# A change to a kernel

A Trainium2 kernel in raw Bass. Each change is traced through the code before it is run; then its result is given, and at the end why.

## The inputs

From the reference program:

~~~python
D_MODEL = 2048
BATCH = 1
SEQ = 256
DEPTH = 2
CHUNK = 64
NORM_EPS = 1e-6
MLSTM_HEADS = 4
MLSTM_DQK = 128
MLSTM_DV = 256
GATE_SOFTCAP = 15.0
RET_HEADS = 4
RET_DK = 256
RET_DV = 256
ROPE_BASE = 10000.0
GDN_QK_HEADS = 16
GDN_V_HEADS = 32
GDN_DK = 128
GDN_DV = 128
CONV_WIDTH = 4
D_FF = -(-8 * D_MODEL // (3 * 256)) * 256
MLSTM_QK_W = MLSTM_HEADS * MLSTM_DQK
MLSTM_V_W = MLSTM_HEADS * MLSTM_DV
RET_QK_W = RET_HEADS * RET_DK
RET_V_W = RET_HEADS * RET_DV
L0_SPLITS = [MLSTM_QK_W, MLSTM_QK_W, MLSTM_V_W, MLSTM_V_W, 2 * MLSTM_HEADS,
             RET_QK_W, RET_QK_W, RET_V_W, RET_V_W]
L0_IN_W = sum(L0_SPLITS)
L0_MIX_W = MLSTM_V_W + RET_V_W
GDN_QK_W = GDN_QK_HEADS * GDN_DK
GDN_V_W = GDN_V_HEADS * GDN_DV
GDN_CONV_C = 2 * GDN_QK_W + GDN_V_W
L1_SPLITS = [GDN_CONV_C, GDN_V_W, GDN_V_HEADS, GDN_V_HEADS]
L1_IN_W = sum(L1_SPLITS)
kernel_name = 'hybrid_mlstm_retention_gdn_trunk'
_drawn_inputs = setup_inputs
def setup_inputs(seed: int = 0) -> dict:
    key = jax.random.key(seed)
    ks = jax.random.split(key, 32)
    f32 = jnp.float32
    def dense(k, fan_in, fan_out):
        return jax.random.normal(k, (fan_in, fan_out), f32) * (fan_in ** -0.5)
    def gain(k, n):
        return 1.0 + 0.02 * jax.random.normal(k, (n,), f32)
    x = jax.random.normal(ks[0], (BATCH, SEQ, D_MODEL), f32)
    positions = jnp.broadcast_to(jnp.arange(SEQ, dtype=jnp.int32)[None, :], (BATCH, SEQ))
    i_bias = 0.1 * jax.random.normal(ks[1], (MLSTM_HEADS,), f32)
    f_bias = jnp.linspace(3.0, 6.0, MLSTM_HEADS, dtype=f32) + 0.1 * jax.random.normal(ks[2], (MLSTM_HEADS,), f32)
    dt = jnp.exp(jax.random.uniform(ks[3], (GDN_V_HEADS,), f32, minval=math.log(1e-3), maxval=math.log(1e-1)))
    return {
        'x': x,
        'positions': positions,
        'l0_norm_mix': gain(ks[4], D_MODEL),
        'l0_w_in': dense(ks[5], D_MODEL, L0_IN_W),
        'l0_gate_bias': jnp.concatenate([i_bias, f_bias]),
        'l0_mlstm_norm': gain(ks[6], MLSTM_V_W),
        'l0_w_out': dense(ks[7], L0_MIX_W, D_MODEL),
        'l0_norm_ffn': gain(ks[8], D_MODEL),
        'l0_w_gate': dense(ks[9], D_MODEL, D_FF),
        'l0_w_up': dense(ks[10], D_MODEL, D_FF),
        'l0_w_down': dense(ks[11], D_FF, D_MODEL),
        'l1_norm_mix': gain(ks[12], D_MODEL),
        'l1_w_in': dense(ks[13], D_MODEL, L1_IN_W),
        'l1_conv_w': jax.random.normal(ks[14], (CONV_WIDTH, GDN_CONV_C), f32) * (CONV_WIDTH ** -0.5),
        'l1_a_log': jnp.log(jax.random.uniform(ks[15], (GDN_V_HEADS,), f32, minval=1.0, maxval=16.0)),
        'l1_dt_bias': dt + jnp.log(-jnp.expm1(-dt)),
        'l1_gdn_norm': gain(ks[16], GDN_DV),
        'l1_w_out': dense(ks[17], GDN_V_W, D_MODEL),
        'l1_norm_ffn': gain(ks[18], D_MODEL),
        'l1_w_gate': dense(ks[19], D_MODEL, D_FF),
        'l1_w_up': dense(ks[20], D_MODEL, D_FF),
        'l1_w_down': dense(ks[21], D_FF, D_MODEL),
        'final_norm': gain(ks[22], D_MODEL),
    }
def setup_inputs(seed=0):
    import zlib
    import numpy as np
    out = dict(_drawn_inputs(seed))
    spreads = {}
    factors = {'l0_mlstm_norm': 6.029,
     'l0_norm_ffn': 3.506,
     'l1_norm_mix': 3.893,
     'l1_gdn_norm': 6.219,
     'l1_norm_ffn': 14.561,
     'final_norm': 8.017}
    for name, (base, spread) in spreads.items():
        noise = np.random.default_rng([zlib.crc32(name.encode()), seed]).standard_normal(out[name].shape)
        drawn = base * np.exp(spread * noise) if base else spread * noise
        out[name] = __import__('jax').numpy.asarray(drawn.astype(out[name].dtype))
    for name, factor in factors.items():
        out[name] = (out[name] * factor).astype(out[name].dtype)
    return out
~~~

## The kernel

This version passes the check below. Parts that the changes do not touch are left out, as marked.

~~~python
from contextlib import ExitStack
import numpy as np
import concourse.bass as bass
from concourse import mybir
F32 = mybir.dt.float32
F32R = mybir.dt.float32r
I32 = mybir.dt.int32
ALU = mybir.AluOpType
ACT = mybir.ActivationFunctionType
AX = mybir.AxisListType
P = 128
SEQ, D = 256, 2048
M = SEQ // P
# ... lines 14 to 16 left out
NB = 512
EPS = 1e-6
SLOTS = 4
MH, MDQK, MDV = 4, 128, 256
RH, RD = 4, 256
# ... lines 22 to 24 left out
LEAF = 32
# ... lines 26 to 31 left out
QR, KR, QM, KM, VR, VM, OM, GR, L0W = 0, 1024, 2048, 2560, 3072, 4096, 5120, 6144, 7168
# ... lines 33 to 37 left out
CONST_PARTS = [("ident", 128), ("upto", 128), ("after", 128), ("ones", 128), ("neg", 384),
               ("low_up", 256), ("decay", RH * 256), ("freq", 128),
# ... lines 40 to 46 left out
def shape_constants():
# ... lines 48 to 65 left out
    for h in range(RH):
# ... lines 67 to 71 left out
PHASES = [("l0a", KT // 2, 4), ("l0b", KT // 2, 2), ("l0c", KT // 2, 8), ("out0", KT // 2, 4), ("gu0", KT // 2, 2 * FF // NB),
          ("dn0", FKT // 2, 4), ("l1", KT // 2, 24), ("out1", KT, 4),
          ("gu1", KT // 2, 2 * FF // NB), ("dn1", FKT // 2, 4)]
UNIT0, BLOCK0, UPB = {}, {}, {}
_u = _b = 0
for _name, _upb, _nb in PHASES:
    UNIT0[_name], BLOCK0[_name], UPB[_name] = _u, _b, _upb
# ... lines 79 to 97 stand in the diff
Z_GATED = [146, 149, 164, 167, 173, 181, 189]
GDN_GATE_STEPS = ["raw", "exp", "log1p", "sums", "sums_exp", "neg"]
GATE_AT = {s: i + 1 for i, s in enumerate(GDN_GATE_STEPS)}
ROUND_AT = [20, 57, 94, 131]
ROUND_SLOTS = 43
DECAYS_AT = lambda r, c: (-2, 0)[c] if r == 0 else (-6, -5)[c]
K, V0, Q, V1 = range(4)
# ... lines 105 to 118 left out
def build(nc, A, out):
    with ExitStack() as ctx:
        def sb(name, shape, dt=F32):
            return ctx.enter_context(nc.sbuf_tensor(name, shape, dt))
        def sem(name):
            return ctx.enter_context(nc.semaphore(name))
# ... lines 125 to 145 left out
        def at(offset, shape, dt=F32):
# ... lines 147 to 150 left out
            return nc.alloc_sbuf_tensor_at(f"arena{next(names)}", shape, dt, offset=arena0 + offset)
        KB = 1024
# ... lines 153 to 155 left out
        pr = at(0, [P, M, L0W])
        mixT_hi = at(56 * KB, [P, KT, SEQ], F32R)
        mixT_lo = at(72 * KB, [P, KT, SEQ], F32R)
        rot = at(56 * KB, [P, RH, 2, P])
        rot_a = at(60 * KB, [P, RH, P])
        rot_b = at(62 * KB, [P, RH, P])
        qmT = at(56 * KB, [P, MH, SEQ])
        kmT = at(60 * KB, [P, MH, SEQ])
        qrT = at(64 * KB, [P, 2 * RH, SEQ])
        krT = at(72 * KB, [P, 2 * RH, SEQ])
        cs = at(80 * KB, [P, 2, M, P])
        ang = at(82 * KB, [P, 2, M, P])
        d_rows = at(80 * KB, [P, 6, P])
# ... lines 169 to 172 left out
        mnorm = at(87 * KB + 512, [P, MH * MDV])
# ... lines 174 to 184 left out
        lam, EA, T = (at(48 * KB, [P, M, HV, P]) for _ in range(3))
        ET = at(56 * KB, [P, M, HV, P])
        A_ = at(64 * KB, [P, M, HV, P])
        k_tail, qs = (at(64 * KB, [P, HV, P]) for _ in range(2))
# ... lines 189 to 217 left out
        aux4 = [aux[i // 2][:, (i % 2) * NB:(i % 2 + 1) * NB] for i in range(4)]
# ... lines 219 to 234 left out
        gw_in = sem("gw_in")
        gw_hi_done = sem("gw_hi_done")
        gw_lo_done = sem("gw_lo_done")
        gw_used = sem("gw_used")
        gates_out = sem("gates_out")
        gates_tr = sem("gates_tr")
        ft_ready = sem("ft_ready")
# ... lines 242 to 247 stand in the diff
        conv_sum = sem("conv_sum")
        conv_silu = sem("conv_silu")
        tok_tr = sem("tok_tr")
        tok_copy = sem("tok_copy")
        lam_set = sem("lam_set")
        d_psum = sem("d_psum")
        d_exp = sem("d_exp")
# ... lines 255 to 279 left out
        gated = sem("gated")
        o_tr = sem("o_tr")
        o_hi = sem("o_hi")
        o_lo = sem("o_lo")
        epi_step = sem("epi_step")
        l1_const = sem("l1_const")
        out_done = sem("out_done")
# ... lines 287 to 294 stand in the diff
                if DECAYS_AT(r, 0) <= u - ROUND_AT[r] < ROUND_SLOTS:
                    gdn(r, u - ROUND_AT[r])
        tokens = lambda c: slice(c * P, (c + 1) * P)
        head = lambda h: slice(h * P, (h + 1) * P)
        flat = lambda t: t.rearrange("p a b -> p (a b)")
        quarter = lambda b: slice(b * LEAF, (b + 1) * LEAF)
        small = lambda slot, a, n: gate_t[:, slot, a:a + n]
# ... lines 302 to 306 left out
        def _(sp):
            def unit(w, u, j, col):
                sp.wait_ge(lo_done, u - (SLOTS - 1))
                sp.dma_start(wraw[:, j % SLOTS, :].rearrange("p (k n) -> p k n", k=2),
                             col_block(w, col)[:, 2 * j:2 * j + 2, :]).then_inc(raw_in[j % SLOTS], 16)
            def first_units(w, col, n):
                for j in range(n):
                    sp.dma_start(wraw[:, j, :].rearrange("p (k n) -> p k n", k=2),
                                 col_block(w, col)[:, 2 * j:2 * j + 2, :]).then_inc(raw_in[j], 16)
            def phase(name, n_body, lo, hi, cols, tiles=range(64)):
                upb = UPB[name]
                with sp.Fori(lo, hi) as i:
                    for b, (wt, col) in enumerate(cols(i)):
                        for j in range(upb):
# ... lines 321 to 323 left out
                            sp.dma_start(wraw[:, s, :].rearrange("p (k n) -> p k n", k=2),
                                         col_block(wt, col)[:, tiles[2 * j]:tiles[2 * j] + 2, :]).then_inc(raw_in[s], 16)
            def gate_columns(w, col, layer):
                sp.dma_start(gw_raw[layer][:].rearrange("p (k n) -> p k n", k=KT),
                             w.rearrange("(k p) n -> p k n", p=P)[:, :, col:col + GW[layer]]).then_inc(gw_in, 16)
# ... lines 329 to 340 left out
            sp.dma_start(mnorm[:], A["l0_mlstm_norm"].rearrange("(a n) -> a n", a=1).to_broadcast([P, MH * MDV])
                         ).then_inc(consts_in, 16)
            gate_columns(w0, L0_GATES, 0)
            for j in range(SLOTS, 2 * UPB["l0a"]):
                unit(w0, j, j % UPB["l0a"], L0_COLS[j // UPB["l0a"]])
            phase("l0a", 2, 1, 2, lambda i: [(w0, i * 2 * NB + L0_COLS[b]) for b in range(2)])
            phase("l0b", 2, 0, 1, lambda i: [(w0, i * 2 * NB + L0_COLS[4 + b]) for b in range(2)])
            for n in range(4):
                for b in range(2):
                    for j in range(UPB["l0c"]):
                        unit(w0, UNIT0["l0c"] + (2 * n + b) * UPB["l0c"] + j, j, L0_COLS[6 + 2 * n + b])
# ... lines 352 to 356 left out
            for b, col in enumerate(l1_cols):
# ... lines 358 to 365 left out
                for j in range(UPB["l1"]):
                    unit(w1, UNIT0["l1"] + b * UPB["l1"] + j, j, col)
# ... lines 368 to 380 left out
        def _(pool):
# ... lines 382 to 388 left out
                    nc.gpsimd.tensor_tensor(lam[:, c], C["after"].unsqueeze(1).to_broadcast([P, HV, P]),
                                            of_round(1, r, c).unsqueeze(2).to_broadcast([P, HV, P]), ALU.mult
                                            ).then_inc(lam_set, 1)
# ... lines 392 to 422 left out
        def _(pe):
            def hi_products(pair, k, hi, lo, slot, kk, first):
                wh = whi[:, slot, kk * NB:(kk + 1) * NB]
                for m in range(M):
                    tok = slice(m * P, (m + 1) * P)
                    nc.tensor.matmul(pair[m], hi[:, k, tok], wh, start=first, stop=False)
# ... lines 429 to 434 left out
            def gemm_block(name, base_u, base_b, hi, lo, slot0, parity, midway=None, fresh=False, between=None, tiles=range(64)):
                upb = UPB[name]
# ... lines 437 to 452 left out
            def gate_products(layer):
                pe.wait_ge(gw_lo_done, layer + 1)
                w = GW[layer]
                o = aux4[2][0:w, 0:SEQ]
# ... lines 457 to 462 left out
            def gate_transposes(layer):
                pe.wait_ge(gates_out, layer + 1)
                w = GW[layer]
                for m in range(M):
                    mm = nc.tensor.transpose(aux4[2 + m][:, 0:w], gates_T[layer][0:w, m * P:(m + 1) * P], ident[0:w, 0:w])
# ... lines 468 to 474 left out
            def body(name, i, n_body, hi, lo, midways, fresh=(), between=None, tiles=range(64)):
                for b in range(n_body):
                    upb = UPB[name]
                    gemm_block(name, i * (n_body * upb) + (UNIT0[name] + b * upb),
                               i * (n_body // 2) + (BLOCK0[name] + b) // 2, hi, lo, b * upb, b % 2,
                               midways[b], b in fresh, between, tiles)
            xs_tile = lambda m, t: xs[:, m, t * P:(t + 1) * P]
            prod_tile = lambda m, t: prod[:, m, t * P:(t + 1) * P]
            def residual_phase(name, hi, lo, transposed, tiles=range(64), last_f=None, between=None):
                done = 4 * (NORM_OF[name] - 1)
                def xt(i, b):
                    def f():
                        pe.wait_ge(acc_read[1 - b], i + (BLOCK0[name] // 2 + b))
                        pe.wait_ge(xlo_done, i * 2 + (done + b + 3))
                        transposes(xs_tile, aux[0], 4).then_inc(xt_ready, 1)
                    return f if transposed else None
                body(name, 0, 2, hi, lo, [last_f, xt(0, 1)], between=between, tiles=tiles)
                with pe.Fori(1, 2) as i:
                    body(name, i, 2, hi, lo, [xt(i, 0), xt(i, 1)], tiles=tiles)
                if transposed:
                    pe.wait_ge(xlo_done, done + 4 + 3)
# ... lines 496 to 503 left out
            def ffn(name, after, n0):
# ... lines 505 to 511 left out
                body(name, 0, 2, hT_hi, hT_lo, [None, None], between=last_x_block(after))
                body(name, 1, 2, hT_hi, hT_lo, [tr(1), None])
                with pe.Fori(2, FF // NB) as i:
                    body(name, i, 2, hT_hi, hT_lo, [tr(i), None])
                return tr(FF // NB), lambda w: pe.wait_ge(flo_done, n0 + FF // NB) if w == FKT // 2 - 3 else None
            def l0(name):
                pe.wait_ge(l0_step, L0_AT[name])
# ... lines 519 to 521 left out
            def l0_mixer():
                pe.wait_ge(consts_in, 16 * 4)
                for i in range(2 * M):
                    yield
                    l0(f"rot{i}_mul")
                    for t in range(2 * RH):
                        mm = nc.tensor.transpose(aux[i % 2][:, t * P:(t + 1) * P], rot[:, t // 2, t % 2, :], ident)
                    mm.then_inc(l0_step, 1)
                yield
                yield
                projected(6)
                l0("log1p")
                for dst, col in ((aux[0], QM), (aux[1], KM)):
                    mm = transposes(lambda m, t: pr[:, m, col + t * P:col + (t + 1) * P], dst, MH)
                mm.then_inc(l0_step, 1)
                for h in range(RH):
                    yield
                    l0("m_trc" if h == 0 else f"r{h - 1}_o_copy")
                    for d in range(2):
                        nc.tensor.matmul(aux4[0][:, 0:SEQ], krT[:, 2 * h + d, 0:P], qrT[:, 2 * h + d, :],
                                         start=d == 0, stop=d == 1)
                    for d in range(2):
                        mm = nc.tensor.matmul(aux4[0][:, SEQ:3 * P], krT[:, 2 * h + d, P:], qrT[:, 2 * h + d, P:],
                                              start=d == 0, stop=d == 1)
                    mm.then_inc(l0_step, 1)
                    yield
# ... lines 548 to 562 stand in the diff
                    nc.tensor.matmul(aux4[2][:, P:3 * P], qmT[:, h, P:], kmT[:, h, :], start=True, stop=True
                                     ).then_inc(l0_step, 1)
                    yield
                    l0(f"m{h}_s_prod")
                    for i in range(3):
                        mm = nc.tensor.transpose(aux4[0][:, i * P:(i + 1) * P], d_sb[:, i * P:(i + 1) * P], ident)
                    mm.then_inc(l0_step, 1)
                    yield
# ... lines 571 to 582 stand in the diff
                v = [pr[:, m, col:col + 256] for m in range(M)]
                nc.tensor.matmul(aux4[2][:, 0:256], st[:, 0:P], v[0], start=True, stop=True)
                nc.tensor.matmul(aux4[2][:, 256:512], st[:, P:2 * P], v[0], start=True, stop=False)
                return nc.tensor.matmul(aux4[2][:, 256:512], st[:, 2 * P:3 * P], v[1], start=False, stop=True)
            def gdn_gates():
                pe.wait_ge(gate_step, GATE_AT["log1p"])
                la = gate_t[:, 1, :]
                nc.tensor.matmul(aux4[2][:, 0:64], C["upto"], la, start=True, stop=True)
                nc.tensor.matmul(aux4[3][:, 0:64], C["after"], la, start=True, stop=True).then_inc(gate_step, 1)
            def gdn(r, s):
# ... lines 593 to 602 left out
                def decays(c, to):
# ... lines 604 to 607 left out
                    mm.then_inc(d_psum, 1)
                def decays_turned(c, to):
                    pe.wait_ge(d_exp, D_AT(r, c))
# ... lines 611 to 613 left out
                def products(first, to):
                    for c in range(M):
                        for h in range(HQ):
                            mm = nc.tensor.matmul(to[:, head(HQ * c + h)], qkT[:, 4 + h, tokens(c)], qkT[:, first + h, tokens(c)],
# ... lines 618 to 653 left out
                if s == DECAYS_AT(r, 1):
                    pe.wait_ge(d_exp, D_AT(r, 0))
# ... lines 656 to 660 left out
                if s == 0:
                    if r:
                        pe.wait_ge(end_dve, END_DVE(r - 1, "o1"))
                    pe.wait_ge(d_exp, D_AT(r, 1))
# ... lines 665 to 716 left out
                if s == 33:
# ... lines 718 to 722 left out
                    if r < ROUNDS - 1:
                        pe.wait_ge(d_exp, D_AT(r + 1, 1))
# ... lines 725 to 743 left out
            body("l0a", 0, 2, hT_hi, hT_lo, [None, None], fresh=(0, 1),
                 between=lambda w: pe.wait_ge(xlo_done, 4) if w == 5 else None)
            body("l0a", 1, 2, hT_hi, hT_lo, [None, None])
            gate_products(0)
            mixer = l0_mixer()
            pe.wait_ge(gates_out, 1)
            body("l0b", 0, 2, hT_hi, hT_lo, [None, None], between=lambda w: l0_slots(mixer, w))
            l0("rot3_copy")
            gate_transposes(0)
            body("l0c", 0, 8, hT_hi, hT_lo, [None] * 8, between=lambda w: l0_slots(mixer, w + 16))
            def last_heads(w):
                if w == 3:
                    next(mixer, None)
                if w == 5:
                    l0("mix3_lo")
# ... lines 759 to 782 left out
            body("l1", 0, 24, hT_hi, hT_lo, [None] * 24, between=between_l1)
# ... lines 784 to 792 left out
        def _(act):
            def body(name, i, n_body, hook):
                upb = UPB[name]
                for b in range(n_body):
                    for j in range(upb):
                        w = b * upb + j
                        s = w % SLOTS
                        act.wait_ge(raw_in[s], i * (n_body * upb // SLOTS * 16) + 16 * ((UNIT0[name] + w) // SLOTS + 1))
                        if not (isinstance(i, int) and i * n_body * upb + UNIT0[name] + w < SLOTS):
                            act.wait_ge(unit_used, i * (n_body * upb) + (UNIT0[name] + w - SLOTS + 1))
                        nc.scalar.activation(whi[:, s, :], wraw[:, s, :], ACT.Copy).then_inc(hi_done, 1)
                        hook(i, b, j)
# ... lines 805 to 807 left out
            def gates_copy(layer):
                act.wait_ge(gw_used, layer + 1)
                w = GW[layer]
                nc.scalar.activation(gates_T[layer][0:w, :], aux4[2][0:w, 0:SEQ], ACT.Copy).then_inc(gates_out, 1)
            def copy_out(name, n, parity, dst, func=ACT.Copy):
                act.wait_ge(unit_used, n * UPB[name] + (UNIT0[name] + UPB[name]))
# ... lines 814 to 833 left out
            def residual_phase(name, first_block=lambda j: None):
# ... lines 835 to 843 left out
                body(name, 0, 2, hook)
                with act.Fori(1, 2) as i:
                    body(name, i, 2, hook)
# ... lines 847 to 850 left out
            def ffn(name, after, n0):
# ... lines 852 to 855 left out
                def hook(i, b, j):
                    first = isinstance(i, int) and i == 0
                    if first and b == 0 and j == 3:
                        last_x_block(after)
                    if first and b == 0 and j == 4:
                        root(NORM_OF[after])
                    if b == 1 and j == 3:
                        if not (first and n0 == 0):
                            act.wait_ge(acc_read[1], i + BLOCK0[name] // 2)
                        copy_out(name, i * 2, 0, lambda m: sg[:, m, :], ACT.Silu)
                    if b == 0 and j == 7 and not first:
                        f_hi(i)
                body(name, 0, 2, hook)
                with act.Fori(1, FF // NB) as i:
                    body(name, i, 2, hook)
# ... lines 871 to 877 left out
            def l0(name):
                act.wait_ge(l0_step, L0_AT[name])
            def done(a):
                a.then_inc(l0_step, 1)
            def head_squares(base, h, to):
                for m in range(M):
                    nc.scalar.activation(aux4[1][:, m * 256:(m + 1) * 256], pr[:, m, base + h * 256:base + (h + 1) * 256],
                                         ACT.Square, accum_out=gate_t[:, 9, to + h * 2 + m:to + h * 2 + m + 1])
            def head_rms(at):
                act.drain()
                return nc.scalar.activation(gate_t[:, 9, 8:16], gate_t[:, 9, at:at + 8], ACT.Sqrt, bias=epsc[:, 0:1], scale=1.0 / 256)
# ... lines 889 to 894 stand in the diff
                    dst = (qrT, krT)[i // M]
                    m = i % M
                    done(nc.scalar.activation(dst[:, :, m * P:(m + 1) * P], aux[i % 2][:, :].rearrange("p (a b) -> p a b", b=P), ACT.Copy))
                yield
                g8 = gate_t[:, 0, 0:16]
                l0("gates")
                done(nc.scalar.activation(g8, g8, ACT.Tanh, scale=1.0 / SOFTCAP))
                l0("cap")
                done(nc.scalar.activation(gate_t[:, 2, 0:8], gate_t[:, 2, 0:8], ACT.Exp, scale=-1.0))
                yield
                l0("m_tr")
                nc.scalar.activation(qmT[:, :, :].rearrange("p a b -> p (a b)"), aux[0][:, :], ACT.Copy)
                done(nc.scalar.activation(kmT[:, :, :].rearrange("p a b -> p (a b)"), aux[1][:, :], ACT.Copy))
                for h in range(RH):
                    yield
                    yield
                    l0(f"r{h}_o_psum")
                    done(nc.scalar.activation(pr[:, :, VR + h * RD:VR + (h + 1) * RD], aux4[2].rearrange("p (m n) -> p m n", m=M), ACT.Copy))
                    act.drain()
                    head_squares(VR, h, 24)
                for h in range(MH):
                    yield
                    l0(f"m{h}_d_max")
                    if h:
                        act.drain()
                        head_squares(VM, h - 1, 16)
                    nc.scalar.activation(p_sb[:, 0:P], d_sb[:, 0:P], ACT.Exp, bias=gate_t[:, 5, 0:1])
                    nc.scalar.activation(p_sb[:, P:3 * P], d_sb[:, P:3 * P], ACT.Exp, bias=gate_t[:, 5, 1:2])
                    done(nc.scalar.activation(gate_t[:, 5, 2:4], gate_t[:, 5, 0:2], ACT.Exp))
                    yield
# ... lines 925 to 936 stand in the diff
                        l0("mix1_lo")
                        done(head_rms(24))
                    yield
                    l0(f"mix{g}_tr")
                    done(nc.scalar.activation(mixT_hi[:, 4 * g:4 * g + 4, :].rearrange("p a b -> p (a b)"), aux[g % 2][:, :], ACT.Copy))
            def pr_out(name, i, b):
                first = {"l0a": QR, "l0b": QM, "l0c": VR}[name]
                copy_out(name, i * 2 + (b - 1), (b + 1) % 2, lambda m: pr[:, m, bass.ds(i * 2 * NB + (first + (b - 1) * NB), NB)],
                         ACT.Silu if name == "l0c" and b > 6 else ACT.Copy)
            def hook_a(i, b, j):
                first = isinstance(i, int) and i == 0 and b == 0
                if first and j == 1:
                    root(0)
                if j == 3 and not first:
                    pr_out("l0a", i, b)
            def hook_b(i, b, j):
                if b == 0 and j == 1:
# ... lines 954 to 968 stand in the diff
                if j == 1:
                    pr_out("l0c", 0, 8)
                if j == 5:
                    next(mixer, None)
            residual_phase("out0", last_heads)
            last_f = ffn("gu0", "out0", 0)
            residual_phase("dn0", last_f)
            def gdn_gates():
# ... lines 977 to 980 left out
                nc.scalar.activation(gate_t[:, 0, :], gate_t[:, 0, :], ACT.Sigmoid).then_inc(gate_step, 1)
                yield
                act.wait_ge(gate_step, GATE_AT["sums"])
                nc.scalar.activation(gate_t[:, 4, :], aux4[2][:, 0:64], ACT.Exp)
                nc.scalar.activation(gate_t[:, 5, :], aux4[3][:, 0:64], ACT.Exp).then_inc(gate_step, 1)
            def gdn(r, s):
# ... lines 987 to 1001 left out
                def exps(c):
                    act.wait_ge(d_psum, D_AT(r, c))
                    nc.scalar.activation(EA[:, c].rearrange("p h n -> p (h n)"), aux[1][:, :], ACT.Exp).then_inc(d_exp, 1)
# ... lines 1005 to 1015 left out
                def level_copy(step, dst, rows, cols):
                    for c in range(M):
                        act.wait_ge(lev_psum, LEVEL_PSUM(r, f"{step}_{c}"))
                        nc.scalar.activation(dst[0:rows, c].rearrange("p h n -> p (h n)"), aux[1][0:rows, c * NB:c * NB + cols], ACT.Copy
# ... lines 1020 to 1128 left out
            def hook_l1(i, b, j):
                w = b * UPB["l1"] + j
# ... lines 1131 to 1138 left out
                if w in (GATES_AT + 7, GATES_AT + 12):
                    next(gates, None)
# ... lines 1141 to 1144 left out
                rounds(gdn, w - AHEAD)
                if w - AHEAD in O_SLOTS:
                    o_split(O_SLOTS.index(w - AHEAD))
            body("l1", 0, 24, hook_l1)
# ... lines 1149 to 1159 left out
        def _(dve):
            V = nc.vector
            def body(name, i, n_body, hook):
                upb = UPB[name]
                for b in range(n_body):
                    for j in range(upb):
                        w = b * upb + j
                        s = w % SLOTS
                        dve.wait_ge(hi_done, i * (n_body * upb) + (UNIT0[name] + w + 1))
                        if not (isinstance(i, int) and i * n_body * upb + UNIT0[name] + w < SLOTS):
                            dve.wait_ge(unit_used, i * (n_body * upb) + (UNIT0[name] + w - SLOTS + 1))
                        V.tensor_tensor(wlo[:, s, :], wraw[:, s, :], whi[:, s, :].bitcast(F32), ALU.subtract).then_inc(lo_done, 1)
                        hook(i, b, j)
# ... lines 1173 to 1191 left out
            def mean_square():
                V.tensor_reduce(mean[:], ssq[:], AX.X, ALU.add).then_inc(mean_done, 1)
            def residual_phase(name, first_block=lambda j: None):
                norm = NORM_OF[name]
                def add(n, parity):
                    dve.wait_ge(unit_used, n * UPB[name] + (UNIT0[name] + UPB[name]))
# ... lines 1198 to 1200 left out
                    V.tensor_tensor(xs[:], acc[parity][:, :, :], x[:, :, bass.ds(n * NB, NB)], ALU.add
                                    ).then_inc(acc_read[parity], 1)
                def hook(i, b, j):
# ... lines 1204 to 1206 left out
                    if j == 3:
                        add(i * 2 + (b - 1), (b + 1) % 2)
                    if j == 7:
                        x_lo(norm, i * 2 + (b - 1))
                body(name, 0, 2, hook)
                with dve.Fori(1, 2) as i:
                    body(name, i, 2, hook)
                def last_x_block(j):
                    if j == 1:
                        add(3, 1)
# ... lines 1217 to 1222 left out
            def ffn(name, after, last_x_block, n0):
                norm = NORM_OF[after]
                def up(i):
                    dve.wait_ge(acc_read[0], i + BLOCK0[name] // 2)
                    dve.wait_ge(unit_used, i * (2 * UPB[name]) + UNIT0[name])
# ... lines 1228 to 1240 left out
                def hook(i, b, j):
                    first = isinstance(i, int) and i == 0
                    if first and b == 0:
                        last_x_block(j)
                    if b == 0 and not first:
# ... lines 1246 to 1249 left out
                body(name, 0, 2, hook)
                body(name, 1, 2, hook)
                with dve.Fori(2, FF // NB) as i:
                    body(name, i, 2, hook)
# ... lines 1254 to 1259 left out
            def log1p(dst, y, w):
                z, z2, p = (gate_t[:, k, 0:w] for k in (5, 6, 7))
                V.tensor_scalar(z, y, 2.0, None, ALU.add)
# ... lines 1263 to 1270 left out
                for k in (13, 11, 9, 7, 5, 3):
                    dve.drain()
                    V.scalar_tensor_tensor(p, p, 1.0 / k, z2, op0=ALU.add, op1=ALU.mult)
                dve.drain()
                V.scalar_tensor_tensor(p, p, 1.0, z, op0=ALU.add, op1=ALU.mult)
# ... lines 1276 to 1284 left out
            nothing = lambda i, b, j: None
            flat2 = lambda t: t.rearrange("p a b -> p (a b)")
            col = lambda k, a, b: gate_t[:, k, a:b]
            def l0(name):
                dve.wait_ge(l0_step, L0_AT[name])
            def done(a):
                a.then_inc(l0_step, 1)
# ... lines 1292 to 1294 left out
            def head_norm(base, gate_col, row, heads=range(4)):
                if heads[0] == 0:
                    V.reciprocal(col(6, 16, 24), col(9, 8, 16))
                    dve.drain()
                for h in heads:
                    for m in range(M):
                        y = pr[:, m, base + h * 256:base + (h + 1) * 256]
                        s = col(6, 16 + 2 * h + m, 17 + 2 * h + m)
                        other = row[:, h * 256:(h + 1) * 256] if row is not None else pr[:, m, gate_col + h * 256:gate_col + (h + 1) * 256]
# ... lines 1304 to 1312 stand in the diff
                V.tensor_scalar(d_rows[:, 0, :], C["after"], lf[0], None, ALU.mult)
                V.tensor_scalar(d_rows[:, 1, :], C["ones"], lf[1], None, ALU.mult)
                V.tensor_scalar(d_rows[:, 2, :], C["after"], lf[1], None, ALU.mult)
# ... lines 1316 to 1322 stand in the diff
                t1, t2 = src[:, :, :, 0], src[:, :, :, 1]
                cos, sin = (cs[:, k, m, :].unsqueeze(1).to_broadcast([P, RH, P]) for k in (0, 1))
                for half, (f1, f2, op) in enumerate(((cos, sin, ALU.subtract), (sin, cos, ALU.add))):
                    V.tensor_tensor(rot_a[:], t1, f1, ALU.mult)
                    V.tensor_tensor(rot_b[:], t2, f2, ALU.mult)
                    dve.drain()
                    a = V.tensor_tensor(rot[:, :, half, :], rot_a[:], rot_b[:], op)
                    if half == 0:
                        dve.drain()
                done(a)
            def l0_mixer():
                dve.wait_ge(consts_in, 16 * 4)
                V.tensor_copy(col(9, 2, 4), gate_t[:, 9, 0:2].bitcast(I32))
                dve.drain()
                for m in range(M):
                    V.tensor_scalar(ang[:, 1, m, :], C["freq"], col(9, 2 + m, 3 + m), None, ALU.mult)
# ... lines 1339 to 1344 left out
                V.tensor_scalar(turns, turns, MAGIC, None, ALU.add)
                dve.drain()
                V.tensor_scalar(turns, turns, -MAGIC, None, ALU.add)
                dve.drain()
                for part in TWO_PI:
                    V.scalar_tensor_tensor(sin_a, turns, -part, sin_a, op0=ALU.mult, op1=ALU.add)
                    dve.drain()
                V.tensor_scalar(cos_a, sin_a, float(np.pi / 2), None, ALU.add)
                dve.drain()
                V.tensor_scalar(turns, cos_a, float(np.pi), -2 * float(np.pi), ALU.is_gt, ALU.mult)
                dve.drain()
                V.tensor_tensor(cos_a, cos_a, turns, ALU.add)
# ... lines 1357 to 1362 stand in the diff
                for i in range(2 * M):
                    yield
                    if i < 2 * M - 1:
                        l0(f"rot{i}_copy")
                        projected(2 if i == 0 else 4)
                        rotate(i + 1)
                yield
                l0("rot3_copy")
                dve.wait_ge(gates_tr, 1)
                for m in range(M):
                    a = V.scalar_tensor_tensor(col(0, 8 * m, 8 * m + 8), aux4[2 + m][:, 0:8], rstd[:, m:m + 1], col(8, 0, 8),
                                               op0=ALU.mult, op1=ALU.add)
                done(a)
                l0("tanh")
                V.tensor_scalar(col(0, 0, 16), col(0, 0, 16), SOFTCAP, None, ALU.mult)
                dve.drain()
                fg = col(0, 0, 16).rearrange("p (m c) -> p m c", m=M)[:, :, 4:8]
                pair = lambda k: col(k, 0, 8).rearrange("p (m c) -> p m c", m=M)
                done(V.scalar_tensor_tensor(pair(2), fg, -1.0, fg, op0=ALU.mult, op1=ALU.max))
                l0("exp")
                log1p(col(3, 0, 8), col(2, 0, 8), 8)
                done(V.scalar_tensor_tensor(pair(4), fg, 0.0, pair(3), op0=ALU.min, op1=ALU.subtract))
                dve.drain()
                yield
                for h in range(RH):
                    yield
                    l0(f"r{h}_s_psum")
                    dec = C["decay"][:, h * 256:(h + 1) * 256]
# ... lines 1391 to 1401 stand in the diff
                    V.tensor_reduce(col(6, 1, 2), d_sb[:, P:3 * P], AX.X, ALU.max)
                    dve.drain()
                    done(V.tensor_scalar(col(5, 0, 2), col(6, 0, 2), -1.0, None, ALU.mult))
                    yield
                    l0(f"m{h}_s_psum")
                    V.scalar_tensor_tensor(d_sb[:, 0:P], aux4[2][:, 0:P], MDQK ** -0.5, p_sb[:, 0:P],
                                           op0=ALU.mult, op1=ALU.mult, accum_out=col(6, 2, 3))
                    V.scalar_tensor_tensor(d_sb[:, P:3 * P], aux4[2][:, P:3 * P], MDQK ** -0.5, p_sb[:, P:3 * P],
                                           op0=ALU.mult, op1=ALU.mult, accum_out=col(6, 3, 4))
                    dve.drain()
                    V.scalar_tensor_tensor(col(6, 4, 6), col(6, 2, 4), -1.0, col(6, 2, 4), op0=ALU.mult, op1=ALU.max)
                    dve.drain()
# ... lines 1414 to 1448 stand in the diff
                if j in (2, 5):
                    next(mixer, None)
            last_x_block = residual_phase("out0", last_heads)
            last_f = ffn("gu0", "out0", last_x_block, 0)
            last_x_block = residual_phase("dn0", last_f)
            def gdn_gates():
                dve.wait_ge(l1_const, 16 * 4)
                dve.wait_ge(gates_tr, 2)
                for m in range(M):
                    mm = slice(32 * m, 32 * m + 32)
                    V.tensor_scalar(gate_t[:, 0, mm], aux4[2 + m][:, 0:32], rstd[:, m:m + 1], None, ALU.mult)
                    V.scalar_tensor_tensor(gate_t[:, 1, mm], aux4[2 + m][:, 32:64], rstd[:, m:m + 1], gate_t[:, 8, 32:64],
                                           op0=ALU.mult, op1=ALU.add)
# ... lines 1462 to 1464 left out
                yield
                dve.wait_ge(gate_step, GATE_AT["exp"])
                log1p(gate_t[:, 3, :], gate_t[:, 2, :], 64)
                V.scalar_tensor_tensor(gate_t[:, 3, :], a_pre, 0.0, gate_t[:, 3, :], op0=ALU.max, op1=ALU.add)
# ... lines 1469 to 1473 left out
                yield
# ... lines 1475 to 1478 left out
            def gdn(r, s):
# ... lines 1480 to 1483 left out
                def conv(b):
                    dve.wait_ge(conv_tap, TOK_AT(r, b))
                    dst = conv_out[b]
                    for lag in range(1, CW):
                        for t in range(4):
                            w = conv_tile(r, b) + t
                            a = V.scalar_tensor_tensor(dst[:, t, lag:], conv_psum[b][:, t * SEQ:(t + 1) * SEQ - lag],
                                                       conv_w[:, w, CW - 1 - lag:CW - lag], dst[:, t, lag:],
                                                       op0=ALU.mult, op1=ALU.add)
# ... lines 1493 to 1500 left out
                def system(c):
                    dve.wait_ge(d_exp, D_AT(r, c))
# ... lines 1503 to 1512 left out
                def leaf(first, last):
                    for j in range(first, last):
                        rows, cols = LEAF - 1 - j, j // 2 + 1
                        p = leaf_p[:, 0:rows * cols].rearrange("p (i c) -> p i c", c=cols)
                        below = leaf_t[:, j + 1:, 0:cols]
                        V.tensor_tensor(p, lead[:, j, j + 1:].unsqueeze(2).to_broadcast([P, rows, cols]),
                                        leaf_t[:, j:j + 1, 0:cols].to_broadcast([P, rows, cols]), ALU.mult)
# ... lines 1520 to 1583 left out
                if s == 35:
                    dve.wait_ge(end_psum, END_PSUM(r, "ks"))
                    for h in range(HV):
                        a = V.scalar_tensor_tensor(rhs1[:, h, :], aux[0][:, head(h)], small(3, 32 + HV + h, 1), v_tok[h // 4][:, 1, h % 4, :],
                                                   op0=ALU.mult, op1=ALU.add)
                    a.then_inc(end_dve, 1)
                if s == 36:
                    dve.wait_ge(end_psum, END_PSUM(r, "o1"))
                    V.tensor_tensor(o_r[:, 1, :], aux[1][:, :], flat(qs[:]), ALU.add).then_inc(end_dve, 1)
# ... lines 1593 to 1624 left out
            def hook_l1(i, b, j):
                w = b * UPB["l1"] + j
# ... lines 1627 to 1630 left out
                if w in (GATES_AT + 6, GATES_AT + 8, GATES_AT + 13):
                    next(gates, None)
                if w in Z_GATED:
                    gate(Z_GATED.index(w))
                rounds(gdn, w - AHEAD)
                if w - AHEAD in O_SLOTS:
                    o_split(O_SLOTS.index(w - AHEAD))
            body("l1", 0, 24, hook_l1)
# ... lines 1639 to 1676 left out
~~~

## The check

Each version is built for the chip and then run in the instruction-level simulator with its race detector on. The run must end, and the outputs must be finite and agree with the reference within bounds. A version can fail by a data race, a semaphore race, a deadlock, NaN or inf, wrong values, a read of memory that it has not written, or a refusal by the build. The simulator fills memory that was never written with NaN and refuses most reads of bytes that still belong to an earlier tile.

## Change 1, to the kernel above

~~~diff
--- before.py
+++ after.py
@@ -79,19 +79,22 @@
     _u += _upb * _nb
     _b += _nb
 UNIT_END, BLOCK_END = _u, _b
-MLSTM_HEAD = ["rows", "d_psum", "d_max", "d_exp", "s_psum", "s_prod", "st_psum", "st_copy", "num_psum", "num_div"]
+MLSTM_HEAD = ["d_psum", "d_max", "d_exp", "s_psum", "s_prod", "st_psum", "st_copy", "num_psum", "num_div"]
 L0_STEPS = (["pos", "sincos"]
             + [f"rot{i}_{s}" for i in range(2 * M) for s in ("mul", "tr", "copy")]
             + ["gates", "tanh", "cap", "exp", "log1p", "m_tr", "m_trc"]
             + [f"r{h}_{s}" for h in range(RH) for s in ("s_psum", "s_dec", "o_psum", "o_copy")]
-            + [f"m{h}_{s}" for h in range(MH) for s in MLSTM_HEAD]
+            + ["m0_d_psum"]
+            + [t for h in range(MH) for s in MLSTM_HEAD[1:]
+               for t in ([f"m{h}_{s}", f"m{h + 1}_d_psum"] if s == "num_psum" and h < MH - 1 else [f"m{h}_{s}"])]
             + ["m_sq", "m_norm"]
             + [f"mix{g}_{s}" for g in range(2) for s in ("tr", "hi", "lo")]
             + ["r_sq"] + [f"{s}{g}" if s == "r_norm" else f"mix{g}_{s}" for g in range(2, 4) for s in ("r_norm", "tr", "hi", "lo")])
 L0_AT = {s: i + 1 for i, s in enumerate(L0_STEPS)}
 AHEAD = 2
 L0_SLOTS = ([0, 3, 5, 7, 9, 16, 17, 33, 35, 37, 39, 41, 43, 45, 47]
-            + [49, 50, 51, 53, 54, 55, 56, 57, 59, 60, 61, 62, 64, 65, 66, 67, 71, 73, 75, 76, 77])
+            + [49, 51, 53, 54, 56, 58, 59, 61, 63, 64, 66, 68, 69, 71, 73, 74, 75, 77])
+L0_ACT_SLOTS = [w if w == 0 or w > 69 else w + 1 for w in L0_SLOTS]
 GATES_AT = 6
 O_SLOTS = [183, 186, 189]
 Z_BLOCK = 16
@@ -242,6 +245,8 @@
         fhi_done = sem("fhi_done")
         flo_done = sem("flo_done")
         l0_step = sem("l0_step")
+        m_rows = sem("m_rows")
+        m_norm_late = sem("m_norm_late")
         gate_step = sem("gate_step")
         conv_tr = sem("conv_tr")
         conv_tap = sem("conv_tap")
@@ -287,8 +292,8 @@
         def col_block(w, col):
             return w.rearrange("(k p) n -> p k n", p=P)[:, :, bass.ds(col, NB)]
         NORM_OF = {"out0": 1, "dn0": 2, "out1": 3, "dn1": 4}
-        def l0_slots(mixer, w):
-            if w in L0_SLOTS:
+        def l0_slots(mixer, w, slots=L0_SLOTS):
+            if w in slots:
                 next(mixer)
         def rounds(gdn, u):
             for r in range(ROUNDS):
@@ -548,15 +553,18 @@
                     l0(f"r{h}_s_dec")
                     projected(8)
                     weighted_values(rs_sb, VR + h * RD).then_inc(l0_step, 1)
-                for h in range(MH):
-                    yield
-                    l0(f"m{h}_rows")
+                def decay_sums(h):
+                    pe.wait_ge(m_rows, h + 1)
                     rows = d_rows[:, :, :].rearrange("p a b -> p (a b)")
                     nc.tensor.matmul(aux4[0][:, 0:P], C["upto"], rows[:, 0:P], start=True, stop=False)
                     nc.tensor.matmul(aux4[0][:, 0:P], C["ones"], rows[:, 5 * P:], start=False, stop=True)
                     nc.tensor.matmul(aux4[0][:, P:3 * P], C["upto"], rows[:, P:3 * P], start=True, stop=False)
                     nc.tensor.matmul(aux4[0][:, P:3 * P], C["ones"], rows[:, 3 * P:5 * P], start=False, stop=True
                                      ).then_inc(l0_step, 1)
+                yield
+                l0(f"r{RH - 1}_o_copy")
+                decay_sums(0)
+                for h in range(MH):
                     yield
                     l0(f"m{h}_d_exp")
                     nc.tensor.matmul(aux4[2][:, 0:P], qmT[:, h, 0:P], kmT[:, h, 0:P], start=True, stop=True)
@@ -571,12 +579,16 @@
                     l0(f"m{h}_st_copy")
                     projected(10)
                     weighted_values(st_sb, VM + h * MDV).then_inc(l0_step, 1)
+                    if h < MH - 1:
+                        decay_sums(h + 1)
                 yield
                 for g in range(4):
                     if g == 2:
                         yield
                     yield
                     l0(("m_norm", "mix0_lo", "r_norm2", "r_norm3")[g])
+                    if g == 1:
+                        pe.wait_ge(m_norm_late, 1)
                     base = (VM if g < 2 else VR) + (g % 2) * 4 * P
                     transposes(lambda m, t: pr[:, m, base + t * P:base + (t + 1) * P], aux[g % 2], 4).then_inc(l0_step, 1)
             def weighted_values(st, col):
@@ -889,6 +901,7 @@
             def l0_mixer():
                 l0("pos")
                 done(nc.scalar.activation(cs[:].rearrange("p a b c -> p (a b c)"), ang[:].rearrange("p a b c -> p (a b c)"), ACT.Sin))
+                yield
                 for i in range(2 * M):
                     yield
                     l0(f"rot{i}_tr")
@@ -925,12 +938,12 @@
                     yield
                     l0(f"m{h}_st_psum")
                     done(nc.scalar.activation(st_sb[:], aux4[0][:, 0:3 * P], ACT.Copy))
-                    yield
+                yield
+                nc.scalar.activation(pr[:, :, OM:OM + 1024], pr[:, :, OM:OM + 1024], ACT.Sigmoid)
                 yield
                 l0(f"m{MH - 1}_num_div")
                 head_squares(VM, MH - 1, 16)
-                head_rms(16)
-                done(nc.scalar.activation(pr[:, :, OM:OM + 1024], pr[:, :, OM:OM + 1024], ACT.Sigmoid))
+                done(head_rms(16))
                 for g in range(4):
                     if g == 2:
                         yield
@@ -954,15 +967,19 @@
                     gates_copy(0)
                 if j == 3:
                     pr_out("l0a" if b == 0 else "l0b", 1 if b == 0 else 0, 2 if b == 0 else 1)
-                l0_slots(mixer, b * UPB["l0b"] + j - AHEAD)
+                l0_slots(mixer, b * UPB["l0b"] + j - AHEAD, L0_ACT_SLOTS)
             def hook_c(i, b, j):
                 if j == 3:
                     pr_out("l0b" if b == 0 else "l0c", 0, 2 if b == 0 else b)
-                l0_slots(mixer, 16 + b * UPB["l0c"] + j - AHEAD)
+                l0_slots(mixer, 16 + b * UPB["l0c"] + j - AHEAD, L0_ACT_SLOTS)
             body("l0a", 0, 2, hook_a)
             gate_hi(0)
-            body("l0a", 1, 2, hook_a)
             mixer = l0_mixer()
+            def hook_a1(i, b, j):
+                hook_a(i, b, j)
+                if b == 1 and j == 1:
+                    next(mixer)
+            body("l0a", 1, 2, hook_a1)
             body("l0b", 0, 2, hook_b)
             body("l0c", 0, 8, hook_c)
             def last_heads(j):
@@ -1304,9 +1321,10 @@
                         a = V.scalar_tensor_tensor(y, y, s, other, op0=ALU.mult, op1=ALU.mult)
                 if row is not None:
                     dve.drain()
-                    a = V.tensor_tensor(pr[:, :, base:base + 1024], pr[:, :, base:base + 1024],
-                                        pr[:, :, gate_col:gate_col + 1024], ALU.mult)
-                done(a)
+                    first, last = heads[0] * 256, heads[-1] * 256 + 256
+                    a = V.tensor_tensor(pr[:, :, base + first:base + last], pr[:, :, base + first:base + last],
+                                        pr[:, :, gate_col + first:gate_col + last], ALU.mult)
+                return a
             def rows(h):
                 lf = [col(4, 4 * m + h, 4 * m + h + 1) for m in range(M)]
                 li = [col(0, 8 * m + h, 8 * m + h + 1) for m in range(M)]
@@ -1316,7 +1334,7 @@
                 V.tensor_scalar(d_rows[:, 4, :], ident, li[1], None, ALU.mult)
                 V.tensor_scalar(d_rows[:, 5, :], ident, li[0], None, ALU.mult)
                 dve.drain()
-                done(V.tensor_tensor(d_rows[:, 3, :], d_rows[:, 0, :], d_rows[:, 5, :], ALU.add))
+                V.tensor_tensor(d_rows[:, 3, :], d_rows[:, 0, :], d_rows[:, 5, :], ALU.add).then_inc(m_rows, 1)
             def rotate(i):
                 m = i % M
                 src = pr[:, m, (QR, KR)[i // M]:(QR, KR)[i // M] + 1024].rearrange("p (h n two) -> p h n two", h=RH, two=2)
@@ -1357,6 +1375,7 @@
                 dve.drain()
                 both = ang[:].rearrange("p a b c -> p (a b c)")
                 done(V.tensor_scalar(both, both, PI_BELOW, -PI_BELOW, ALU.min, ALU.max))
+                yield
                 l0("sincos")
                 projected(2)
                 rotate(0)
@@ -1391,11 +1410,17 @@
                     V.tensor_tensor(rs_sb[:, 0:256], aux4[0][:, 0:256], dec, ALU.mult)
                     done(V.tensor_tensor(rs_sb[:, 256:384], aux4[0][:, 256:384], dec[:, 0:P], ALU.mult))
                     yield
+                def divided(h):
+                    for m in range(M):
+                        a = V.tensor_scalar(pr[:, m, VM + h * MDV:VM + (h + 1) * MDV], aux4[2][:, m * 256:(m + 1) * 256],
+                                            col(6, 6 + m, 7 + m), None, ALU.mult)
+                    done(a)
+                rows(0)
                 for h in range(MH):
-                    l0("r3_o_copy" if h == 0 else f"m{h - 1}_num_div")
-                    rows(h)
                     yield
                     l0(f"m{h}_d_psum")
+                    if h:
+                        divided(h - 1)
                     V.tensor_tensor(d_sb[:], aux4[0][:, 0:3 * P], C["neg"], ALU.add)
                     dve.drain()
                     V.tensor_reduce(col(6, 0, 1), d_sb[:, 0:P], AX.X, ALU.max)
@@ -1414,35 +1439,35 @@
                     V.tensor_tensor(col(6, 4, 6), col(6, 4, 6), col(5, 2, 4), ALU.max)
                     dve.drain()
                     done(V.reciprocal(col(6, 6, 8), col(6, 4, 6)))
-                    yield
-                    yield
-                    l0(f"m{h}_num_psum")
-                    for m in range(M):
-                        a = V.tensor_scalar(pr[:, m, VM + h * MDV:VM + (h + 1) * MDV], aux4[2][:, m * 256:(m + 1) * 256],
-                                            col(6, 6 + m, 7 + m), None, ALU.mult)
-                    done(a)
+                    if h < MH - 1:
+                        rows(h + 1)
+                    yield
+                yield
+                l0(f"m{MH - 1}_num_psum")
+                divided(MH - 1)
                 yield
                 l0("m_sq")
-                head_norm(VM, OM, mnorm[:])
+                done(head_norm(VM, OM, mnorm[:], range(0, 2)))
+                head_norm(VM, OM, mnorm[:], range(2, 4)).then_inc(m_norm_late, 1)
                 for g in range(4):
                     if g == 2:
                         yield
                         l0("r_sq")
                         dve.wait_ge(acc_read[0], BLOCK0["out0"] // 2)
-                        head_norm(VR, GR, None, range(0, 2))
+                        done(head_norm(VR, GR, None, range(0, 2)))
                     if g == 3:
                         yield
                         l0("mix2_lo")
                         dve.wait_ge(acc_read[1], BLOCK0["out0"] // 2)
-                        head_norm(VR, GR, None, range(2, 4))
+                        done(head_norm(VR, GR, None, range(2, 4)))
                     yield
                     l0(f"mix{g}_hi")
                     done(V.tensor_tensor(flat2(mixT_lo[:, 4 * g:4 * g + 4, :]), aux[g % 2][:, :],
                                          flat2(mixT_hi[:, 4 * g:4 * g + 4, :]).bitcast(F32), ALU.subtract))
             body("l0a", 0, 2, lambda i, b, j: recip(0) if b == 0 and j == 1 else None)
             gate_lo(0)
-            body("l0a", 1, 2, nothing)
             mixer = l0_mixer()
+            body("l0a", 1, 2, lambda i, b, j: next(mixer) if b == 0 and j == 1 else None)
             body("l0b", 0, 2, lambda i, b, j: l0_slots(mixer, b * UPB["l0b"] + j - AHEAD))
             body("l0c", 0, 8, lambda i, b, j: l0_slots(mixer, 16 + b * UPB["l0c"] + j - AHEAD))
             def last_heads(j):
~~~

### Trace

1. Hunks in order.
   - `L0_STEPS`: `rows` is dropped and `m{h+1}_d_psum` is placed between `m{h}_num_psum` and `m{h}_num_div`.
   - `L0_SLOTS` goes from 36 entries to 33. `L0_ACT_SLOTS` is new.
   - Semaphores `m_rows` and `m_norm_late` are added. `l0_slots` takes `slots`.
   - PE: `decay_sums(h)` writes `aux4[0]`. Head 0 runs alone, and later heads follow `weighted_values` into `aux4[2]`. A late wait is added at g == 1.
   - ACT: a yield after Sin, one yield fewer per head, Sigmoid on OM moved earlier, `done(head_rms(16))`, and Sin started in l0a.
   - DVE: `head_norm` by halves, `rows` increments `m_rows`, `divided` is deferred, and the angles start in l0a.

2. Does `l0_step` count in the listed order? For head 0, PE gives m0_d_psum, DVE d_max, ACT d_exp, PE s_psum, DVE s_prod (the reciprocal), PE st_psum, ACT st_copy, PE num_psum. PE then gives m1_d_psum from `decay_sums(1)`. DVE waits `m1_d_psum`, runs `divided(0)` with `done(a)` = num_div, then gives d_max. That equals the list. For h = 3 there is no next d_psum: num_psum, then `l0("m3_num_psum")`, `divided(3)`, num_div, m_sq. The two consecutive PE increments come from one engine whose matmuls complete in order (the Trainium skill's TensorE page), and DVE waits for the larger count. No other engine can supply either.

3. PSUM. `decay_sums(h+1)` overwrites `aux4[0]`, whose last reader is ACT's `st_sb` copy; PE passed `l0(f"m{h}_st_copy")` first. `aux4[2]` holds the numerators until `divided(h)`. PE next writes it after `m{h+1}_d_exp`, which follows num_div in the count. During `divided`, PE may be in weight products only, in accumulator banks, since its next mixer write waits on d_exp. ACT's squares use `aux4[1]`, the other half of `aux[0]`. The first mix transpose into `aux[0]` waits m_norm, after m_sq. These hold.

4. `d_rows`. `rows(1)` is written after DVE passed `m0_d_psum`, so PE has read `rows(0)`. The drain before the final add covers the other five rows, and `m_rows` rises on that add. PE waits 1, 2, 3, 4 and DVE gives 1 through 4. `rows(0)` loses its wait on `r3_o_copy`. `d_rows` spans 80 to 83 KB; `krT` ends at 80 KB. `cs` and `ang` at 80 to 84 KB were last read by DVE's rotations and by the Sin, all earlier. The offset of `rs_sb`, which PE may still be reading, is in a left-out line; nothing printed places it on `d_rows`.

5. `d_sb` and `p_sb`. DVE rewrites `d_sb` after m1_d_psum, later in the count than PE's transposes (st_psum). ACT rewrites `p_sb` after m1_d_max, past DVE's s_prod. `divided(h-1)` reads columns 6:8 of slot 6; the reduces write 0:2, and the next reciprocal follows on DVE.

6. Do the generators agree on slots? PE: first next at 0, rot at 3, 5, 7, 9, m_tr at 17, retention 33 to 47, `decay_sums(0)` 49, then m0 at 51, 53, 54; m1 at 56, 58, 59; m2 at 61, 63, 64; m3 at 66, 68, 69; empty 71; mix0 73; mix1 74; empty 75; mix2 77; mix3 in `last_heads`.
   DVE: r0 33 ... r3 45, `rows(0)` 47, m0 d_max 49, s_prod 51, m1 54 and 56, m2 59 and 61, m3 64 and 66, `divided(3)` 69, norm 71, mix0 73, mix1 74, r_norm2 75, mix2 77.
   ACT: rot copies 4, 6, 8, 10; gates 17; m_tr 18; r copies 36, 40, 44, 48; m0 d_exp 50, st_copy 54; m1 55, 59; m2 60, 64; m3 65, 69; Sigmoid 70; squares 71; mix 73, 74; r_sq 75; mix2 77. Thirty-three nexts each.

7. Can the later ACT slots deadlock? ACT slot a follows unit a + 2, which needs unit a − 2 used. PE held at slot p has used through p, so a ≤ p + 2 suffices. PE54 waits ACT54, PE56 waits ACT55, PE59 waits ACT59, PE64 waits ACT64, PE69 waits ACT69, PE51 waits ACT50, PE49 waits ACT48. PE5 waits DVE3, which waits ACT4. DVE16 waits ACT17: its unit 19 needs raw data gated by lo_done 16, and DVE has passed unit 18. At slot 17 ACT first runs the l0b copy-out, needing unit 15 used; PE needs no later DVE work for that. At the tail, PE73 waits DVE71, ACT71, DVE69, PE69. PE77 waits DVE75, ACT75, DVE74, ACT74, PE74. DVE75's `acc_read[0]` of 7 comes from the copy at ACT unit 75, before slot 73. No cycle.

8. Sigmoid moved before the final drain: is the last OM copy ordered? That copy is at `hook_c` b = 6, j = 3, column 3072 + 5·512 = 5632 = OM + 512. The same hook then reaches slot 16 + 51 − 2 = 65, m3_d_max, where `act.drain()` runs. Sigmoid at 70 is behind that drain. Its result reaches DVE because `head_rms` drains before the Sqrt that now carries m_sq.

9. Half norms. Heads 0 and 1 cover VM + 0:512, exactly what g == 0 transposes; g == 1 takes VM + 512:1024 and waits `m_norm_late`. The reciprocal runs only for `heads[0] == 0`, and its columns persist to the second call. `head_rms(24)` comes after mix1_lo. The retention callers all wrap in `done`. mixT_lo ends at 88 KB and meets `mnorm` (from 87.5 KB) only in tile 15, written by DVE at g == 3 after its reads.

10. Early start. DVE makes the angles at l0a iteration 1, unit 1, waiting `consts_in` 64; the printed constant load precedes the waiting units on SP. ACT's Sin at b = 1, j = 1 waits pos, given a block earlier. Both touch 80 to 84 KB, above `pr` (ends 56 KB). Could gate weights lie there? Formerly DVE wrote `ang` at slot 0, past a `hi_done` that ACT raises only after `gates_copy(0)`, so `ang` followed `gate_products` then. `cs` followed `gates_copy` too; the gate operands' addresses are left out. The initial norm is finished on DVE by then. `rotate(0)` still waits sincos and `projected(2)` at slot 0.

11. Weighing. Order, banks, slots and drains close on printed lines. The riskiest new accesses are `rows(0)` into `d_rows` without the retention wait, closed against known buffers by the 80 KB base and by `pe.wait_ge(m_rows, h + 1)`, and the early `ang` and `cs` writes. What remains is only unseen aliasing. The forecast is a pass.

Verdict before the run: it passes the check (chance of passing: 84 in 100).

### Result

The version passed the check. It also gave the right result on a Trainium2 chip.

## Why change 1 passed

A near version failed with a semaphore race:

~~~text
SemaphoreRace: DVE (I-17137) waits for semaphore $132 l0_step >= 46, which can be met by PE (I-3585) (incremented it to 46) and also by DVE (I-17135) (incremented it to 47): on hardware the wait may pass after either.
~~~

From that version to this one:

~~~diff
--- before.py
+++ after.py
@@ -1412,5 +1412,4 @@
                     yield
                 def divided(h):
-                    l0(f"m{h}_num_psum")
                     for m in range(M):
                         a = V.tensor_scalar(pr[:, m, VM + h * MDV:VM + (h + 1) * MDV], aux4[2][:, m * 256:(m + 1) * 256],
@@ -1420,7 +1419,7 @@
                 for h in range(MH):
                     yield
+                    l0(f"m{h}_d_psum")
                     if h:
                         divided(h - 1)
-                    l0(f"m{h}_d_psum")
                     V.tensor_tensor(d_sb[:], aux4[0][:, 0:3 * P], C["neg"], ALU.add)
                     dve.drain()
@@ -1445,4 +1444,5 @@
                     yield
                 yield
+                l0(f"m{MH - 1}_num_psum")
                 divided(MH - 1)
                 yield
~~~

The step list puts `m{h+1}_d_psum` before `m{h}_num_div`. By recount m0_num_psum is 45, m1_d_psum 46 and m0_num_div 47. PE gives 45 and 46. DVE gives 47 through `done(a)` in `divided(0)`. All share one counter, so DVE may add its increment only once PE's 46 is in.

The line that ensures this is `l0(f"m{h}_d_psum")` standing before `if h: divided(h - 1)`. DVE waits for 46, divides the numerators in `aux4[2]`, and only then raises the count to 47. That one wait also covers num_psum. After the last head no further d_psum exists, so `l0(f"m{MH - 1}_num_psum")` guards `divided(MH - 1)`.

The near version waited for num_psum inside `divided`, incremented, and then waited for 46. From 45, either PE's `decay_sums` or DVE's own division could supply the increment to 46. The message names that wait, `l0_step >= 46`, and both increments, PE to 46 and DVE to 47. Had DVE's come first, it could have read `aux4[0]` before the decay sums were complete; that outcome is not run. The deciding rule is the message's: a wait must not be one that an increment it did not count can meet; such an increment is safe when it is ordered after the wait or after the increments that the wait counted. The step order comes from the code.

The trace in hindsight. The forecast was right. Step 2 decided it: DVE waits m1_d_psum, then divides and increments, so only PE can supply 45 and 46. One count is false. Step 6, "Thirty-three nexts each": 33 holds for the slots, but DVE and ACT also advance the mixer once inside l0a, so they make 34 to PE's 33 before `last_heads`. The slot positions given for all three engines recount correctly. Steps 4 and 10 left doubts on left-out lines, the place of `rs_sb` and of the gate operands. The simulator pass, with its race detector, settles that no race or wrong value arises there; the separate chip run also gave the right result.

To carry over. When a step of one engine is moved ahead of another engine's step on a shared counting semaphore, check that the second engine's own increment comes after its wait for the moved step, or is otherwise ordered after the moved step's increment, and check the last trip separately.
